# A change to a kernel

A Trainium2 kernel in raw Bass. Each change is traced through the code before it is run; then its result is given, and at the end why.

## The inputs

From the reference program:

~~~python
D_MODEL = 1024
BATCH = 1
SEQ = 256
DEPTH = 2
CHUNK = 64
CONV_CH = 512
CONV_WIDTH = 3
GLA_HEADS = 4
GLA_DK = 64
GLA_DV = 128
GLA_KW = GLA_HEADS * GLA_DK
GLA_VW = GLA_HEADS * GLA_DV
GATE_RANK = 16
GATE_NORMALIZER = 16.0
GATE_LOG_MIN = -1.0
MIX_WIDTH = CONV_CH + GLA_VW
IN_WIDTH = 3 * CONV_CH + 2 * GLA_KW + 2 * GLA_VW + GATE_RANK
IN_SPLITS = (
    CONV_CH,
    2 * CONV_CH,
    3 * CONV_CH,
    3 * CONV_CH + GLA_KW,
    3 * CONV_CH + 2 * GLA_KW,
    3 * CONV_CH + 2 * GLA_KW + GLA_VW,
    3 * CONV_CH + 2 * GLA_KW + 2 * GLA_VW,
)
D_FF = 2816
N_EXPERTS = 8
TOP_K = 2
D_FF_EXPERT = 2816
N_DENSE = (DEPTH + 1) // 2
N_MOE = DEPTH // 2
DEEPNORM_ALPHA = (2.0 * DEPTH) ** 0.25
DEEPNORM_BETA = (8.0 * DEPTH) ** -0.25
LN_EPS = 1e-5
RMS_EPS = 1e-6
N_A = DEPTH // 2
N_B = DEPTH - N_A
PLE_DIM = 256
FOX_HEADS = 16
FOX_HEAD_DIM = D_MODEL // FOX_HEADS
FOX_IN = 3 * D_MODEL + FOX_HEADS
FOX_GATE_BIAS = 3.0
MLA_HEADS = 16
QK_NOPE_DIM = 128
BLOCK_Q = 128
def setup_inputs(seed=0):
    out = dict(first_inputs(seed))
    for name, value in second_inputs(seed + 1).items():
        if name != "x":
            out[name + "_2"] = value
    return out
def setup_inputs(seed=0):
    import zlib
    import numpy as np
    out = dict(_drawn_inputs(seed))
    spreads = {}
    factors = {'gk_b': 8.0,
     'gla_norm_w': 5.828,
     'ple_b_gate_2': 8.0,
     'fox_b_f_2': 44.576,
     'mla_q_norm_2': 8.0,
     'kv_norm_2': 8.0}
    for name, (base, spread) in spreads.items():
        noise = np.random.default_rng([zlib.crc32(name.encode()), seed]).standard_normal(out[name].shape)
        drawn = base * np.exp(spread * noise) if base else spread * noise
        out[name] = __import__('jax').numpy.asarray(drawn.astype(out[name].dtype))
    for name, factor in factors.items():
        out[name] = (out[name] * factor).astype(out[name].dtype)
    return out
~~~

## The kernel

This version passes the check below. Parts that the changes do not touch are left out, as marked.

~~~python
from contextlib import ExitStack
from functools import partial
import numpy as np
import concourse.bass as bass
from concourse import mybir
F32 = mybir.dt.float32
F32R = mybir.dt.float32r
U32 = mybir.dt.uint32
ALU = mybir.AluOpType
ACT = mybir.ActivationFunctionType
AX = mybir.AxisListType
P = 128
S = 256
T = S // P
D = 1024
KD = D // P
# ... lines 17 to 39 left out
FOX_H = 16
# ... lines 41 to 49 left out
RW = 2
RD = 2
WSLOT = 4096
DSLOT = 2048
NEED_WIDE = 16
# ... lines 55 to 179 left out
def build(nc, I, out):
# ... lines 181 to 200 left out
    with ExitStack() as ctx:
        def sb(name, cols, dt=F32, rows=P):
            return ctx.enter_context(nc.sbuf_tensor(name, [rows, cols], dt))
        def sem(name):
            return ctx.enter_context(nc.semaphore(name))
        G = ctx.enter_context(nc.psum_tensor("G", [P, 2, 512], F32))
        TB = ctx.enter_context(nc.psum_tensor("TB", [P, 2, 512], F32))
        A = ctx.enter_context(nc.psum_tensor("A", [P, 4, 512], F32))
        wide = [sb(f"wide{i}", WSLOT) for i in range(RW)]
# ... lines 210 to 233 left out
        def split_tensor(name, cols, at):
            return nc.alloc_sbuf_tensor_at(name, [P, cols], F32R, offset=at)
        uh = split_tensor("u_hi", KD * S, arena_at)
        ul = split_tensor("u_lo", KD * S, arena_at + 4 * 2048)
# ... lines 238 to 240 left out
        hth = split_tensor("hidden_hi", 2 * S, hT_at)
        htl = split_tensor("hidden_lo", 2 * S, hT_at + 4 * 2 * S)
# ... lines 243 to 309 left out
        fkz = area(BIG + 6144, FOX_H, S)
        krz = area(3072, 2, S)
        ncT = area(BIG + 14336, S)
        fls = area(BIG + 14624, T, FOX_H)
        flt = area(BIG + 14656, T, FOX_H)
        qnw = area(BIG + 14688, QLORA)
        kvnw = area(BIG + 15072, KVLORA)
        bfrow = area(BIG + 15328, FOX_H)
# ... lines 318 to 363 left out
        wide_full = [sem(f"wide_full{i}") for i in range(RW)]
        wide_full2 = [sem(f"wide_full2_{i}") for i in range(RW)]
# ... lines 366 to 394 left out
        gla_kv = sem("gla_chunk_states")
        gla_state = sem("gla_states_ready")
        gla_out = sem("gla_heads_out")
        gla_squares = sem("gla_squares_summed")
        gla_normed = sem("gla_heads_normed")
        gla_silu = sem("gla_silu_ready")
        gla_y = sem("gla_half_ready")
        gla_z = sem("conv_terms_ready")
# ... lines 403 to 408 stand in the diff
        hi_ready = sem("hi_ready")
        lo_ready = sem("lo_ready")
        up_used = sem("up_used")
        down0_used = sem("down0_used")
        moe_full = [sem(f"moe_full{j}") for j in range(WIDE_RING)]
        moe_down_full = [sem(f"moe_down_full{j}") for j in range(DOWN_RING)]
        moe_used = sem("moe_piece_used")
        moe_silu = sem("moe_silu_ready")
# ... lines 417 to 459 left out
        def raw_piece(n, at):
# ... lines 461 to 465 left out
            return (wide[(n.w + j // 4) % RW][:, (j % 4) * 1024:(j % 4 + 1) * 1024], moe_full[j % WIDE_RING], j, WIDE_RING)
# ... lines 467 to 498 left out
        def _(sp):
            released = []
            state_w = {"w": 0}
            def wait_slot(half=1):
                w = state_w["w"]
                if w >= RW:
                    s, v = released[w - RW]
# ... lines 506 to 508 left out
            def fill(view_k, kt, cols, freed_by):
                w = state_w["w"]
                dst = wide[w % RW][:, 0:kt * cols].rearrange("p (k c) -> p k c", k=kt)
                cut = (kt + 1) // 2
                wait_slot(0)
                sp.dma_start(dst[:, 0:cut], view_k[:, 0:cut]).then_inc(wide_full[w % RW], 16)
                wait_slot()
                sp.dma_start(dst[:, cut:kt], view_k[:, cut:kt]).then_inc(wide_full2[w % RW], 16)
# ... lines 517 to 526 left out
            def fill_ada(l):
# ... lines 528 to 531 left out
                for h, k in enumerate(GROUP_0_WIDE):
                    w = state_w["w"]
                    wait_slot(h % 2)
                    full = (wide_full, wide_full2)[h % 2]
                    sp.dma_start(wide[w % RW][:, h % 2 * ADA_COLS:(h % 2 + 1) * ADA_COLS], ada_row(l, 0, k)) \
                        .then_inc(full[w % RW], 16)
# ... lines 538 to 544 left out
            def mixer_half(l, c, half, n):
# ... lines 546 to 549 left out
                rows = slice(4 * half, 4 * half + 4)
                sp.dma_start(wide[w % RW][:, :].rearrange("p (k c) -> p k c", k=KD)[:, rows], v[:, rows]) \
                    .then_inc((wide_full, wide_full2)[half][w % RW], 16)
# ... lines 553 to 555 left out
            def load_up(slot, gate, up, at):
                gv = wide[slot][:, :].rearrange("p (k h f) -> p k h f", k=KD, h=2)
                sp.dma_start(gv[:, :, 0], kview(gate)[:, :, bass.ds(at, FU)]).then_inc(wide_full[slot], 16)
                sp.dma_start(gv[:, :, 1], kview(up)[:, :, bass.ds(at, FU)]).then_inc(wide_full2[slot], 16)
# ... lines 560 to 562 left out
            for kind, arg, n, _ in steps:
# ... lines 564 to 580 left out
                elif kind == "ffn":
                    gate, up, dn = swiglu(arg)
                    def step_in(j, c):
                        if j >= RW:
                            sp.wait_ge(lo_ready, up_pieces(c - RW, 3) + n.lo)
                        load_up((n.w + j) % RW, gate, up, c * FU)
# ... lines 587 to 596 left out
                    for c in range(3):
                        if c < RW:
# ... lines 599 to 606 left out
                    for c in range(RW, NU):
                        released.append((lo_ready, n.lo + up_pieces(c, 3)))
                    state_w["w"] += NU - RW
                elif kind == "moe":
                    gates, ups, dns = I["moe_w_gate"][0], I["moe_w_up"][0], I["moe_w_down"][0]
                    sp.wait_ge(ada_used, ADA_ROWS * DEPTH)
                    def load_piece(p, at):
                        what, e, u, q = PIECES[at]
                        dst, full, j, ring = raw_piece(n, at)
# ... lines 616 to 618 left out
                        if what == "down":
                            row = u * WCOLS + q * P
                            sp.dma_start(dst, dns[2 * p + e, row:row + P, :]).then_inc(full, 16)
                        elif what == "both":
                            halves = dst.rearrange("p (k h f) -> p k h f", k=2, h=2)
                            for h, part in enumerate((gates, ups)):
                                sp.dma_start(halves[:, :, h], kview(part[2 * p + e])[:, 2 * q:2 * q + 2, u * WCOLS:FF]) \
                                    .then_inc(full, 16)
                        else:
                            part = (gates if what == "gate" else ups)[2 * p + e]
                            sp.dma_start(dst.rearrange("p (k f) -> p k f", k=2),
                                         kview(part)[:, 2 * q:2 * q + 2, u * WCOLS:(u + 1) * WCOLS]).then_inc(full, 16)
# ... lines 631 to 640 left out
                    for half in range(2):
                        released[half - RW] = (lo_ready, n.lo + (PAIRS - 1) * PAIR + UP_PIECES[84 + 4 * half - 1] + 1)
                elif kind == "kvdown":
                    fill(kview(I["kv_w_down_2"]), KD, KVLORA + ROPE, (g_done, n.g + 2))
                elif kind == "fox":
# ... lines 646 to 648 left out
                    fill(v[:, :, 3 * D:3 * D + FOX_H], KD, FOX_H, (g_done, n.g + 14))
# ... lines 650 to 668 left out
        def _(pe):
# ... lines 670 to 675 left out
            def wide_ready(w):
                pe.wait_ge(wide_full[w % RW], NEED_WIDE * (w // RW + 1))
                pe.wait_ge(wide_full2[w % RW], NEED_WIDE * (w // RW + 1))
            def slot(w, kt, cols):
                return wide[w % RW][:, 0:kt * cols].rearrange("p (k c) -> p k c", k=kt)
            def mm(o, lhsT, rhs, start, stop):
                return nc.tensor.matmul(o, lhsT, rhs, start=start, stop=stop, skip_group_check=True)
            def tok(t):
                return slice(t * P, (t + 1) * P)
            def project(g, t, aT, kt, rhs_of, cols):
                open_g(g)
                for k in range(kt):
                    last = mm(G[:, g % 2, 0:cols], aT[:, k, tok(t)], rhs_of(k), k == 0, k == kt - 1)
                return last.then_inc(g_done, 1)
            def project_T(g, lhs_of, aT, kt):
                open_g(g)
                for k in range(kt):
                    last = mm(G[:, g % 2, 0:S], lhs_of(k), aT[:, k, :], k == 0, k == kt - 1)
# ... lines 694 to 733 left out
            uhv = uh[:, :].rearrange("p (k s) -> p k s", k=KD)
            ulv = ul[:, :].rearrange("p (k s) -> p k s", k=KD)
            hthv = hth[:, :].rearrange("p (f s) -> p f s", f=2)
            htlv = htl[:, :].rearrange("p (f s) -> p f s", f=2)
            def mm3(o, a_hi, a_lo, b_hi, b_lo, start, stop):
                mm(o, a_hi, b_hi, start, False)
                mm(o, a_hi, b_lo, False, False)
                return mm(o, a_lo, b_hi, False, stop)
# ... lines 742 to 745 left out
            def linear(n, chunks, act_hi, act_lo, kpp, open_chunk, out_of, done, per_bank, turned=(), second_half=None, between=None):
                for c in range(chunks):
                    for q in range(4):
                        pe.wait_ge(lo_ready, n.lo + 4 * c + q + 1)
                        if q == 0:
                            open_chunk(c)
                        hi = l_hi[q % 2][:, :].rearrange("p (k c) -> p k c", k=kpp)
                        lo = l_lo[q % 2][:, :].rearrange("p (k c) -> p k c", k=kpp)
                        if second_half and c == 0 and q < 2:
                            head_products(n, q, second_half, act_hi, act_lo, out_of)
                            continue
                        for kk in range(kpp):
                            k = kpp * q + kk
                            for b in range(2):
                                o = out_of(c, b)
                                start, stop = k == 0, k == 4 * kpp - 1
                                if c in turned:
                                    for f in range(2):
                                        at = slice((2 * b + f) * P, (2 * b + f + 1) * P)
                                        last = mm3(o[:, f * S:(f + 1) * S], hi[:, kk, at], lo[:, kk, at],
                                                   act_hi[:, k, :], act_lo[:, k, :], start and f == 0, stop)
                                else:
                                    last = mm3(o, act_hi[:, k, tok(b)], act_lo[:, k, tok(b)], hi[:, kk, :], lo[:, kk, :],
                                               start, stop)
                                if stop and (per_bank or b):
                                    last.then_inc(done, 1)
                        if q < 3:
                            last.then_inc(lin_used, 1)
                        if between:
                            between(c, q)
# ... lines 776 to 1083 left out
            def run_all(n, i):
# ... lines 1085 to 1094 left out
                def down_product(e, u):
# ... lines 1096 to 1098 left out
                    for q in range(unit_chunks(u)):
                        at = PIECE_AT["down", e, u, q]
                        pe.wait_ge(lo_ready, i * PAIR + (n.lo + at + 1))
                        for t in range(T):
                            for half in range(2):
                                cols = slice(half * 512, half * 512 + 512)
                                rows = slice(q * S + t * P, q * S + t * P + P)
                                last = mm3(A[:, 2 * t + half, :], all_hi[:, rows], all_lo[:, rows], w_hi[at % RING][:, cols],
# ... lines 1107 to 1132 left out
            def ada_product(row, k, bank):
                for j in range(4):
                    last = mm(bank[32 * j:32 * j + 32, :], condT[:, k:k + 1].to_broadcast([P, 32]),
# ... lines 1136 to 1140 left out
            def ada_spread_rows(group, banks, js=range(4)):
                pe.wait_ge(ada_rows_ready, group + 1)
                for j in js:
# ... lines 1144 to 1147 left out
                    mm(banks[j % len(banks)], ones[32 * j:32 * j + 1, :], ada_rows[32 * j:32 * j + 1, :], True, True) \
                        .then_inc(ada_spread, 1)
            def kv_up(n, c):
                w = n.w + 2 * c
                wide_ready(w)
                wr = wide[w % RW][:, :].rearrange("p (k h d) -> p k h d", k=2, h=8)
# ... lines 1154 to 1160 left out
            for index, (kind, arg, n, before) in enumerate(steps):
                if kind == "ada":
                    pe.wait_ge(g_read, n.g) if n.g else None
                    if arg == 0:
                        pe.wait_ge(s_c, 16)
                        pe.wait_ge(one_ready, 1)
                        for k in range(KD):
                            last = mm(TB[:, 0, k:k + 1], c_row[:, tok(k)], one, True, True)
                        last.then_inc(c_turned, 1)
                        pe.wait_ge(cond_ready, 1)
                    for k in range(KD):
                        if k in GROUP_0_WIDE:
                            h = GROUP_0_WIDE.index(k)
                            w = n.w + h // 2
                            pe.wait_ge((wide_full, wide_full2)[h % 2][w % RW], NEED_WIDE * (w // RW + 1))
                            ada_product(wide[w % RW][:, h % 2 * ADA_COLS:(h % 2 + 1) * ADA_COLS], k, G[:, 0, :])
# ... lines 1177 to 1214 left out
                elif kind == "gla":
                    pe.wait_ge(t_evac, n.tg)
                    def low_product():
                        pe.wait_ge(gla_low_lo, arg + 1)
                        for k in range(KD):
                            cols = slice(k * RANK, (k + 1) * RANK)
                            last = mm3(A[0:RANK, 0, 0:S], low_hi[:, cols], low_lo[:, cols], uhv[:, k, :], ulv[:, k, :],
                                       k == 0, k == KD - 1)
                        last.then_inc(gla_low, 1)
                    def logits():
                        pe.wait_ge(s_gla, 64 * (arg + 1))
                        pe.wait_ge(gla_low_T, arg + 1)
                        for t in range(T):
                            o = A[:, 1, t * KW:(t + 1) * KW]
                            mm(o, ones[0:1, :], gkb[0:1, :], True, False)
                            last = mm(o, glowT[0:RANK, tok(t)], gkw2[0:RANK, :], False, True)
                        last.then_inc(gla_logit, 1)
                    def decay_sums():
                        pe.wait_ge(gla_gk, arg + 1)
                        for t in range(T):
                            for a in range(2):
                                last = mm(A[:, 0, t * 4 + a * 2:t * 4 + a * 2 + 2], gk[:, t, tok(a)], C("chunks"), True, True)
                        last.then_inc(gla_dec, 1)
                    def running_sums(t):
# ... lines 1239 to 1241 left out
                        mm(bank[:, 0:KW], C("cum"), gk[:, t, :], True, True)
                        mm(bank[:, KW:2 * KW], C("suffix"), gk[:, t, :], True, True).then_inc(gla_cum, 1)
# ... lines 1244 to 1251 left out
                    def scores():
                        pe.wait_ge(gla_turns, 2 * (arg + 1))
                        for f in range(2):
                            r = slice(DK * f, DK * f + DK)
                            for j in range(2 * T):
                                a, t = divmod(j, T)
                                last = mm(A[:, f, tok(j)], gkT[r, a, tok(t)], gqT[r, a, tok(t)], True, True)
                            last.then_inc(gla_scores, 1)
                    def chunk_state(c):
# ... lines 1261 to 1265 left out
                        t, r = c // 2, slice(CHUNK * (c % 2), CHUNK * (c % 2) + CHUNK)
                        for a in range(2):
                            last = mm(A[:, c % 2, a * KW:(a + 1) * KW], proj[r, t, C_K + a * P:C_K + (a + 1) * P],
                                      proj[r, t, C_V + a * KW:C_V + (a + 1) * KW], True, True)
                        last.then_inc(gla_kv, 1)
                    def heads_out(t):
                        pe.wait_ge(gla_state, 2 * arg + t + 1)
                        bank = A[:, 1 - t, :]
                        for h in range(HEADS):
                            mm(bank[:, tok(h)], stm[:, h % 2, T * (h // 2) + t, :],
                               proj[:, t, C_V + h * DV:C_V + (h + 1) * DV], h == 0, False)
                        for f in range(2):
                            c = 2 * t + f
                            if c:
                                q = slice(CHUNK * f, CHUNK * f + CHUNK)
                                for a in range(2):
                                    last = mm(bank[q, a * KW:(a + 1) * KW],
# ... lines 1283 to 1285 left out
                    def conv_sum(t):
# ... lines 1287 to 1289 left out
                        mm(o, C("shift1"), z1[:, t, :], True, False)
                        if t:
                            mm(o, C("cross1"), z1[:, t - 1, :], False, False)
                            mm(o, C("cross2"), proj[:, t - 1, C_H:C_H + CONV], False, False)
                        mm(o, C("shift2"), proj[:, t, C_H:C_H + CONV], False, True).then_inc(gla_conv, 1)
                    def between(c, q):
# ... lines 1296 to 1328 left out
                    linear(n, 6, uhv, ulv, 2, open_banks(n), gla_bank, g_done, True, between=between)
                elif kind in ("out1", "out2"):
                    pe.wait_ge(t_evac, n.tg)
                    pe.wait_ge(acc_free, n.free)
                    if kind == "out1":
                        layer = arg[1]
                        def between(c, q):
# ... lines 1336 to 1339 left out
                        out_product(n, 2, uhv, ulv, 2, lambda c, b: A[:, 2 * b + c, :], between if arg[0] == "w_out" else None)
# ... lines 1341 to 1346 left out
                elif kind == "moe":
# ... lines 1348 to 1350 left out
                    full = pe.value_load(crowded[0:1, 0:1], min_val=0, max_val=1)
                    with pe.If(full == 0):
# ... lines 1353 to 1358 left out
                elif kind == "router":
# ... lines 1360 to 1362 left out
                    for k in range(KD):
                        cols = slice(k * EXPERTS, (k + 1) * EXPERTS)
                        last = mm3(G[0:EXPERTS, n.g % 2, 0:S], rout_hi[:, cols], rout_lo[:, cols], uhv[:, k, :], ulv[:, k, :],
# ... lines 1366 to 1373 left out
                    for t in range(T):
                        g = n.g + 2 + t
                        open_g(g)
                        last = mm(G[:, g % 2, 0:EXPERTS], C("tri"), member[:, t, :], True, t == 0)
                        if t:
                            mm(G[:, g % 2, 0:EXPERTS], ones, member[:, 0, :], False, True)
                            mm(G[:, g % 2, EXPERTS:2 * EXPERTS], ones, member[:, 0, :], True, False)
                            last = mm(G[:, g % 2, EXPERTS:2 * EXPERTS], ones, member[:, 1, :], False, True)
                        last.then_inc(g_done, 1)
                elif kind == "kvdown":
                    pe.wait_ge(t_evac, n.tg)
                    wide_ready(n.w)
                    wv = slot(n.w, KD, KVLORA + ROPE)
                    for t in range(T):
                        project(n.g + t, t, uT, KD, lambda k: wv[:, k, :], KVLORA + ROPE)
                    pe.wait_ge(dve_ready, n.dve + 3)
                    transposes(n.tg, [ckv[:, t, tok(k)] for k in range(2) for t in range(T)])
                    transposes(n.tg + 1, [krd[:, t, :] for t in range(T)])
# ... lines 1392 to 1407 stand in the diff
                    for t in range(T):
                        o = TB[0:FOX_H, n.tg % 2, tok(t)]
                        last = mm(o, fls[:, t, :], C("tri"), True, t == 0)
                        if t:
                            last = mm(o, fls[:, 0, :], ones, False, True)
                    last.then_inc(t_done, 1)
                    pe.wait_ge(t_evac, n.tg + 1)
                    pe.wait_ge(g_read, n.g + 14)
                    def fox_scores(o, t, h):
                        mm(o, fqT[:, h // 2, tok(t)], fkz[:, h, 0:P * (t + 1)], True, False)
                        return mm(o, ident[:, h:h + 1].to_broadcast([P, P]), ncT[:, 0:P * (t + 1)], False, True)
                    attention(n, n.g + 14, n.tg + 1, n.act + 2, fox_scores, FOX_D)
                elif kind == "mla":
                    pe.wait_ge(t_evac, n.tg)
                    wide_ready(n.w + 1)
                    wv = slot(n.w + 1, KD, QLORA)
                    pe.wait_ge(acc_free, n.free)
                    for t in range(T):
                        for k in range(KD):
                            last = mm(A[:, t, 0:QLORA], uT[:, k, tok(t)], wv[:, k, :], k == 0, k == KD - 1)
# ... lines 1428 to 1433 left out
                    for c in range(4):
                        wide_ready(n.w + 3 + c)
                        wr = wide[(n.w + 3 + c) % RW][:, 0:12 * (NOPE + ROPE)].rearrange(
# ... lines 1437 to 1448 left out
                    def mla_scores(o, t, h):
                        mm(o, qnT[:, h, tok(t)], knT[:, h, 0:P * (t + 1)], True, False)
                        return mm(o, qrT[:, h // 2, tok(t)], krz[:, h % 2, 0:P * (t + 1)], False, True)
                    attention(n, n.g + 48, n.tg + 6, n.act + 2, mla_scores, VH)
                elif kind == "ple":
                    linear(n, 2, uhv, ulv, 2, open_banks(n), linear_bank, g_done, True, second_half=second_half)
# ... lines 1455 to 1459 left out
                    wide_ready(n.w + 2)
                    wv = slot(n.w + 2, 2, D)
                    for t in range(T):
                        for half in range(2):
                            for k in range(2):
                                last = mm(A[:, 2 * t + half, :], pT[:, k, tok(t)],
# ... lines 1466 to 1468 left out
        def _(act):
# ... lines 1470 to 1476 left out
            def evac(tg, dst, cols=4 * P, rows=P, func=ACT.Copy, scale=1.0):
# ... lines 1478 to 1502 left out
            def linear(n, pieces, done=None, done_of=None, ring=(l_hi[0][:, :], l_hi[1][:, :]), slots=range(6)):
                for p in pieces:
                    c, q = divmod(p, 4)
                    w = n.w + slots[c]
                    if q % 2 == 0:
                        half = wide_full2 if q else wide_full
                        act.wait_ge(half[w % RW], NEED_WIDE * (w // RW + 1))
                    depth = len(ring)
                    if p >= depth:
                        last_c, last_q = divmod(p - depth, 4)
                        if last_q == 3:
                            act.wait_ge(done, done_of(last_c))
                        else:
                            act.wait_ge(lin_used, n.lin + 3 * last_c + last_q + 1)
                    nc.scalar.activation(ring[p % depth], wide[w % RW][:, q * 1024:(q + 1) * 1024], ACT.Copy) \
                        .then_inc(hi_ready, 1)
            def gather_rows(group, bank):
# ... lines 1520 to 1522 left out
                nc.scalar.activation(ada_rows[:, :], bank, ACT.Copy).then_inc(ada_rows_ready, 1)
            def rounder(n, past, third_free, by_tile=False):
                def piece(j, c, q):
                    if q < 4:
                        w = n.w + j
                        act.wait_ge(wide_full[w % RW], ring_count((c - j) + past, w, RW, NEED_WIDE))
                        act.wait_ge(wide_full2[w % RW], ring_count((c - j) + past, w, RW, NEED_WIDE))
                        raw = wide[w % RW][:, q * 1024:(q + 1) * 1024]
# ... lines 1531 to 1548 left out
                    nc.scalar.activation(to[:, :], raw, ACT.Copy).then_inc(hi_ready, 1)
                return piece
            def run_packed(n):
                def round_piece(p, at):
                    raw, full, _, _ = raw_piece(n, at)
                    loaded, per_pair = raw_loads(at)
                    act.wait_ge(full, p * per_pair + loaded)
                    nc.scalar.activation(w_hi[at % RING][:, :], raw, ACT.Copy).then_inc(hi_ready, 1)
# ... lines 1557 to 1561 left out
                def turned(p, e, u):
# ... lines 1563 to 1565 left out
                    nc.scalar.activation(hth[:, 0:cols], TB[:, unit % 2, 0:cols], ACT.Copy).then_inc(moe_hi, 1)
                def back(p):
# ... lines 1568 to 1570 left out
                    nc.scalar.activation(put_back.rearrange("p e s -> p (e s)"), TB[:, 1, :], ACT.Copy) \
                        .then_inc(moe_back, 1)
                def outputs(p, e):
                    if p or e:
                        act.wait_ge(moe_scattered, 2 * (2 * p + e))
                    nc.scalar.activation(packed_out, A[:, 2 * e:2 * e + 2, :].rearrange("p h c -> p (h c)"), ACT.Copy) \
                        .then_inc(moe_packed, 1)
                def gathered(p, j):
                    act.wait_ge(moe_gathered, 8 * p + 2 * j + 1)
                    nc.scalar.activation(uh[:, :].rearrange("p (e k s) -> p k e s", e=2, k=KD)[:, 2 * j:2 * j + 2],
                                         A[:, 0, :].rearrange("p (k e s) -> p k e s", k=2, e=2), ACT.Copy) \
# ... lines 1582 to 1618 left out
            def run_all(n, i):
                def round_piece(at):
                    raw, full, _, _ = raw_piece(n, at)
                    loaded, per_pair = raw_loads(at)
                    act.wait_ge(full, i * per_pair + loaded)
                    act.wait_ge(moe_used, i * PAIR + (at + 1))
                    nc.scalar.activation(w_hi[at % RING][:, :], raw, ACT.Copy).then_inc(hi_ready, 1)
# ... lines 1626 to 1638 left out
                def turned(e, u):
                    act.wait_ge(moe_turned, i * (2 * UNITS) + (e * UNITS + u + 1))
                    for b in range(unit_chunks(u) // 2):
                        last = nc.scalar.activation(all_hi[:, b * 512:(b + 1) * 512], TB[:, b, :], ACT.Copy)
# ... lines 1643 to 1651 left out
            def run_dense(n):
# ... lines 1653 to 1656 left out
                def turned(j, c):
                    act.wait_ge(t_done, c + (n.tg + 1))
                    nc.scalar.activation(hth[:, :], TB[:, (n.tg + j) % 2, :], ACT.Copy).then_inc(act_ready, 1)
                def turned_tile(t):
                    tg = n.tg + NU - 1 + t
                    act.wait_ge(t_done, tg + 1)
                    at = (slice(None), slice(None), slice(t * P, (t + 1) * P))
                    nc.scalar.activation(hth[:, :].rearrange("p (f s) -> p f s", f=2)[at],
                                         TB[:, tg % 2, :].rearrange("p (f s) -> p f s", f=2)[at], ACT.Copy) \
# ... lines 1666 to 1692 left out
            def read_bank(g, dst, cols):
                act.wait_ge(g_done, g + 1)
                nc.scalar.activation(flat(dst), G[:, g % 2, 0:cols], ACT.Copy).then_inc(g_read, 1)
# ... lines 1696 to 1703 left out
            for index, (kind, arg, n, before) in enumerate(steps):
# ... lines 1705 to 1707 left out
                elif kind == "ada":
                    gather_rows(3 * arg, G[:, 0, :])
                    act.wait_ge(s_low, 16 * (arg + 1))
                    nc.scalar.activation(low_hi[:, :], low_raw, ACT.Copy).then_inc(gla_low_hi, 1)
                elif kind in ("trs8", "trs16"):
# ... lines 1713 to 1716 left out
                    elif next_kind:
                        linear(m, range(2))
                    groups = 4 if kind == "trs16" else 2
                    dst = (yh if kind == "trs16" else uh)[:, :].rearrange("p (k s) -> p k s", k=4 * groups)
                    for i in range(T * groups):
                        t, j = turn_order(i, groups, before)
                        act.wait_ge(t_done, n.tg + i + 1)
                        nc.scalar.activation(dst[:, 4 * j:4 * j + 4, t * P:(t + 1) * P],
                                             TB[:, (n.tg + i) % 2, :].rearrange("p (k s) -> p k s", k=4), ACT.Copy) \
                            .then_inc(act_ready, 1)
                elif kind in ("out1", "out2"):
                    chunks = 2 if kind == "out1" else 4
                    for p in range(2, 4 * chunks):
                        c, q = divmod(p, 4)
                        w = n.w + c
                        if q % 2 == 0:
                            act.wait_ge((wide_full2 if q else wide_full)[w % RW], NEED_WIDE * (w // RW + 1))
# ... lines 1734 to 1737 left out
                        nc.scalar.activation(out_tiles(c == chunks - 1, q)[0][:, :],
                                             wide[w % RW][:, q * 1024:(q + 1) * 1024], ACT.Copy).then_inc(hi_ready, 1)
                elif kind == "tr8":
                    if plan[index + 1][0] == "mla":
                        kv_read(n, 0)
                    for i in range(2 * T):
                        t, j = divmod(i, 2)
                        act.wait_ge(t_done, n.tg + i + 1)
                        nc.scalar.activation(uT[:, 4 * j:4 * j + 4, t * P:(t + 1) * P],
                                             TB[:, (n.tg + i) % 2, :].rearrange("p (k s) -> p k s", k=4), ACT.Copy) \
                            .then_inc(t_evac, 1)
                elif kind == "gla":
# ... lines 1750 to 1767 left out
                    nc.scalar.activation(glowT[0:RANK, :], A[0:RANK, 0, 0:S], ACT.Copy).then_inc(gla_low_T, 1)
                    for p in range(2, 24):
                        linear(n, (p,), g_done, lambda c: n.g + 2 * c + 2)
# ... lines 1771 to 1778 left out
                        if p == 9:
                            for bank, dst in enumerate((gqT, gkT)):
                                act.wait_ge(gla_turned, 2 * arg + bank + 1)
                                nc.scalar.activation(flat(dst), A[:, bank, :], ACT.Copy).then_inc(gla_turns, 1)
# ... lines 1783 to 1794 left out
                    if arg == 0:
                        act.wait_ge(s_rout, 16)
                        nc.scalar.activation(rout_hi[:, :], routw[:, :], ACT.Copy).then_inc(rout_hi_ready, 1)
                elif kind == "ffn":
                    run_dense(n)
                elif kind == "moe":
                    act.wait_ge(dve_ready, n.dve)
                    full = act.value_load(crowded[0:1, 0:1], min_val=0, max_val=1)
                    with act.If(full == 0):
# ... lines 1804 to 1807 left out
                elif kind == "router":
                    act.wait_ge(src_ready, n.src)
                    for t in range(T):
                        nc.scalar.activation(l_hi[t][:, :], src[:, t, :], ACT.Copy).then_inc(moe_src_hi, 1)
                    act.wait_ge(dve_ready, n.dve + 1)
                    nc.scalar.activation(e2, gap, ACT.Exp).then_inc(act_ready, 1)
                elif kind == "kvdown":
                    for t in range(T):
                        act.wait_ge(g_done, n.g + t + 1)
                        sum_squares(n.g + t, t, 0, KVLORA, sg[:, t * KVLORA:(t + 1) * KVLORA], True)
                    evac(n.tg, ckvT)
# ... lines 1819 to 1824 stand in the diff
                    attention(n.tg + 1, 0)
                elif kind == "mla":
                    for t in range(T):
                        act.wait_ge(dq_done, t + 1)
                        nc.scalar.activation(hbuf[:, t * QLORA:(t + 1) * QLORA], A[:, t, 0:QLORA], ACT.Square,
                                             accum_out=ssq[:, t, 0:1]).then_inc(act_ready, 1)
                    kv_read(n, 1)
                    evac(n.tg, cqT[:, 0:2, :])
# ... lines 1833 to 1841 left out
                elif kind == "ple":
                    linear(n, range(2, 8), g_done, lambda c: n.g + 2 * c + 2)
# ... lines 1844 to 1913 left out
        def _(dve):
# ... lines 1915 to 1926 left out
            def log_sigmoid(g, scratch, cols, a):
                dve.wait_ge(act_ready, a)
                V.scalar_tensor_tensor(out=scratch, in0=G[:, g % 2, 0:cols], scalar=0.0, in1=scratch,
                                       op0=ALU.min, op1=ALU.subtract).then_inc(g_read, 1)
# ... lines 1931 to 1935 left out
            def rope(dst, lo, hi, cos, sin, t1):
# ... lines 1937 to 1939 left out
                link(V.tensor_tensor(dst[0], dst[0], t1, ALU.subtract))
# ... lines 1941 to 1968 left out
            def weighted(n, at, t, b, fox):
                width, size = (FOX_D, 8) if fox else (VH, 4)
                heads = slice(b * size, (b + 1) * size)
# ... lines 1972 to 1977 left out
            def linear_rest(n, c, q, slots=range(6)):
                at = q % 2
                dve.wait_ge(hi_ready, n.lo + 4 * c + q + 1)
                V.tensor_tensor(l_lo[at][:, :], wide[(n.w + slots[c]) % RW][:, q * 1024:(q + 1) * 1024],
                                l_hi[at][:, :].bitcast(F32), ALU.subtract).then_inc(lo_ready, 1)
# ... lines 1983 to 1989 left out
            def linear(n, chunks, evac, slots=range(6), between=None):
                for c in range(chunks + 1):
                    for q in range(4):
                        if c < chunks and (c or q >= 2):
                            linear_rest(n, c, q, slots)
                        if q == 1 and c and evac:
                            for b in range(2):
                                dve.wait_ge(g_done, n.g + 2 * (c - 1) + b + 1)
                                evac(c - 1, b).then_inc(g_read, 1)
                        if between:
                            between(c, q)
            def resters(n, units, past, by_tile=False):
                def piece(j, c, q):
                    to = q
                    if q < 4:
                        raw = wide[(n.w + j) % RW][:, q * 1024:(q + 1) * 1024]
# ... lines 2006 to 2012 left out
                    V.tensor_tensor(w_lo[to][:, :], raw, w_hi[to][:, :].bitcast(F32), ALU.subtract).then_inc(lo_ready, 1)
                return piece
            def run_packed(n):
                def rest(p, at):
                    dve.wait_ge(hi_ready, n.lo + p * PAIR + at + 1)
                    V.tensor_tensor(w_lo[at % RING][:, :], raw_piece(n, at)[0], w_hi[at % RING][:, :].bitcast(F32),
                                    ALU.subtract).then_inc(lo_ready, 1)
# ... lines 2020 to 2023 left out
                def turned(p, e, u):
# ... lines 2025 to 2027 left out
                    V.tensor_tensor(htl[:, 0:cols], TB[:, unit % 2, 0:cols], hth[:, 0:cols].bitcast(F32),
                                    ALU.subtract).then_inc(moe_lo, 1)
# ... lines 2030 to 2097 left out
            def run_all(n, i):
                def rest(at):
                    dve.wait_ge(hi_ready, i * PAIR + (n.lo + at + 1))
                    V.tensor_tensor(w_lo[at % RING][:, :], raw_piece(n, at)[0], w_hi[at % RING][:, :].bitcast(F32),
                                    ALU.subtract).then_inc(lo_ready, 1)
# ... lines 2103 to 2139 left out
            def run_dense(n):
# ... lines 2141 to 2148 left out
                def turned_tile(t):
# ... lines 2150 to 2152 left out
                    V.tensor_tensor(htl[:, :].rearrange("p (f s) -> p f s", f=2)[at],
                                    TB[:, tg % 2, :].rearrange("p (f s) -> p f s", f=2)[at],
                                    hth[:, :].rearrange("p (f s) -> p f s", f=2)[at].bitcast(F32),
                                    ALU.subtract).then_inc(t_evac, 1)
# ... lines 2157 to 2189 left out
            def lower_half(kind, n, i, groups, before=None):
# ... lines 2191 to 2195 left out
                V.tensor_tensor(lo[at], TB[:, (n.tg + i) % 2, :].rearrange("p (k s) -> p k s", k=4),
                                hi[at].bitcast(F32), ALU.subtract).then_inc(t_evac, 1)
# ... lines 2198 to 2279 left out
            for index, (kind, arg, n, before) in enumerate(steps):
                if kind == "start":
                    V.memset(one, 1.0).then_inc(one_ready, 1)
                elif kind == "ada":
# ... lines 2284 to 2286 left out
                    V.tensor_tensor(low_lo[:, :], low_raw, low_hi[:, :].bitcast(F32), ALU.subtract).then_inc(gla_low_lo, 1)
# ... lines 2288 to 2294 left out
                elif kind == "gla":
                    def gates():
                        dve.wait_ge(gla_log, arg + 1)
                        terms = lsg.rearrange("p t c -> p (t c)")
                        link(V.scalar_tensor_tensor(out=terms, in0=A[:, 1, :], scalar=0.0, in1=terms,
                                                    op0=ALU.min, op1=ALU.subtract))
# ... lines 2301 to 2314 left out
                    def states(c):
                        dve.wait_ge(gla_kv, 3 * arg + c + 1)
                        dve.wait_ge(gla_dec_ready, arg + 1)
                        for f in range(2):
                            r = slice(DK * f, DK * f + DK)
# ... lines 2320 to 2354 left out
                    def between(c, q):
# ... lines 2356 to 2398 left out
                    def read_out(c, b):
# ... lines 2400 to 2412 left out
                    linear(n, 6, read_out, between=between)
                    if arg == 0:
                        dve.wait_ge(rout_hi_ready, 1)
                        V.tensor_tensor(rout_lo[:, :], routw[:, :], rout_hi[:, :].bitcast(F32), ALU.subtract) \
# ... lines 2417 to 2432 left out
                elif kind == "moe":
                    dve.wait_ge(dve_ready, n.dve)
                    full = dve.value_load(crowded[0:1, 0:1], min_val=0, max_val=1)
                    with dve.If(full == 0):
# ... lines 2437 to 2442 left out
                elif kind in ("out1", "out2"):
                    def between(c, q):
# ... lines 2445 to 2449 left out
                    for p in range(2, 4 * chunks):
# ... lines 2451 to 2453 left out
                        V.tensor_tensor(lo[:, :], wide[(n.w + c) % RW][:, q * 1024:(q + 1) * 1024], hi[:, :].bitcast(F32),
                                        ALU.subtract).then_inc(lo_ready, 1)
                        if arg[0] == "w_out":
                            between(c, q)
# ... lines 2458 to 2465 left out
                elif kind == "router":
                    def source_low(t):
                        dve.wait_ge(moe_src_hi, t + 1)
                        V.tensor_tensor(l_lo[t][:, :], src[:, t, :], l_hi[t][:, :].bitcast(F32), ALU.subtract) \
# ... lines 2470 to 2477 left out
                    V.tensor_tensor(gap, top8[:, :, 1], top8[:, :, 0], ALU.subtract).then_inc(dve_ready, 1)
# ... lines 2479 to 2526 left out
                elif kind == "fox":
                    def read_out(c, b):
                        if c < 2:
                            at = 4 * c + 2 * b
                            return V.tensor_scalar(flat(fqT[:, at:at + 2, :]), linear_bank(c, b), FOX_D ** -0.5, None,
                                                   ALU.mult)
                        if c < 4:
                            at = 2 * (4 * (c - 2) + 2 * b)
                            pair = linear_bank(c, b).rearrange("p (a s) -> p a s", a=2)
                            for odd in range(2):
                                last = V.tensor_scalar(fkz[:, at + odd:at + odd + 3:2, :], pair,
# ... lines 2538 to 2545 stand in the diff
                    dve.wait_ge(g_read, n.g + 14)
                    attention(n, n.g + 14, n.tg + 1, 0, True)
                    V.tensor_copy(nmax[0:1, 0:1], rinv[0:1, 0, 0:1]).then_inc(src_ready, T)
                elif kind == "mla":
                    for t in range(T):
                        mean_eps(t, 1, QLORA, n.act + 1 + t)
                    for t in range(T):
                        dve.wait_ge(pool_ready, n.pool + t + 1)
# ... lines 2554 to 2558 left out
                    for c in range(4):
                        heads = slice(4 * c, 4 * c + 4)
# ... lines 2561 to 2574 left out
                elif kind == "ple":
                    dve.wait_ge(s_ple, 32 * (arg + 1))
                    linear(n, 2, lambda c, b: V.tensor_tensor(gt[:, b, c * 512:(c + 1) * 512], linear_bank(c, b),
# ... lines 2578 to 2598 left out
~~~

## The check

Each version is built for the chip and then run in the instruction-level simulator with its race detector on. The run must end, and the outputs must be finite and agree with the reference within bounds. A version can fail by a data race, a semaphore race, a deadlock, NaN or inf, wrong values, a read of memory that it has not written, or a refusal by the build. The simulator fills memory that was never written with NaN and refuses most reads of bytes that still belong to an earlier tile.

## Change 1, to the kernel above

~~~diff
--- before.py
+++ after.py
@@ -403,6 +403,8 @@
         gla_conv = sem("conv_sums")
         gla_conv_read = sem("conv_sums_read")
         s_ln = sem("ln_params_loaded")
+        gate_hi_ready = sem("fox_gate_hi_ready")
+        gate_lo_ready = sem("fox_gate_lo_ready")
         s_attn = sem("attn_params_loaded")
         s_ple = sem("ple_params_loaded")
         s_out = sem("out_stored")
@@ -1392,16 +1394,16 @@
                 elif kind == "fox":
                     pe.wait_ge(t_evac, n.tg)
                     linear(n, 6, uhv, ulv, 2, open_banks(n), linear_bank, g_done, True, turned=(0, 1, 2, 3))
-                    wide_ready(n.w + 6)
+                    pe.wait_ge(gate_lo_ready, 1)
                     pe.wait_ge(s_attn, 48)
-                    wv6 = slot(n.w + 6, KD, FOX_H)
                     for t in range(T):
                         g = n.g + 12 + t
                         open_g(g)
                         mm(G[:, g % 2, 0:FOX_H], ones[0:1, :], bfrow[0:1, :], True, False)
                         for k in range(KD):
-                            mm(G[:, g % 2, 0:FOX_H], uhv[:, k, tok(t)].bitcast(F32), wv6[:, k, :], False, False)
-                            last = mm(G[:, g % 2, 0:FOX_H], ulv[:, k, tok(t)].bitcast(F32), wv6[:, k, :], False, k == KD - 1)
+                            cols = slice(k * FOX_H, (k + 1) * FOX_H)
+                            last = mm3(G[:, g % 2, 0:FOX_H], uhv[:, k, tok(t)], ulv[:, k, tok(t)], hth[:, cols], htl[:, cols],
+                                       False, k == KD - 1)
                         last.then_inc(g_done, 1)
                     pe.wait_ge(dve_ready, n.dve + 2)
                     pe.wait_ge(g_read, n.g + 12)
@@ -1819,6 +1821,10 @@
                     evac(n.tg + 1, krT, S)
                 elif kind == "fox":
                     linear(n, range(2, 24), g_done, lambda c: n.g + 2 * c + 2)
+                    w = n.w + 6
+                    for full in (wide_full, wide_full2):
+                        act.wait_ge(full[w % RW], NEED_WIDE * (w // RW + 1))
+                    nc.scalar.activation(hth[:, 0:KD * FOX_H], wide[w % RW][:, 0:KD * FOX_H], ACT.Copy).then_inc(gate_hi_ready, 1)
                     for t in range(T):
                         log_gate(n.g + 12 + t, flt[:, t, :], FOX_H)
                     evac(n.tg, ncT[0:FOX_H, :], S, FOX_H, ACT.Copy, -1.0)
@@ -2538,8 +2544,13 @@
                                                        C("chunks")[:, odd:odd + 1], None, ALU.mult)
                             return last
                         return V.tensor_copy(fv[:, b, (c - 4) * 512:(c - 3) * 512], linear_bank(c, b))
+                    def gate_rest(c, q):
+                        if (c, q) == (6, 0):
+                            dve.wait_ge(gate_hi_ready, 1)
+                            V.tensor_tensor(htl[:, 0:KD * FOX_H], wide[(n.w + 6) % RW][:, 0:KD * FOX_H],
+                                            hth[:, 0:KD * FOX_H].bitcast(F32), ALU.subtract).then_inc(gate_lo_ready, 1)
                     V.memset(ncT, 0.0)
-                    linear(n, 6, read_out)
+                    linear(n, 6, read_out, between=gate_rest)
                     for t in range(T):
                         log_sigmoid(n.g + 12 + t, flt[:, t, :], FOX_H, n.act + 1 + t)
                         V.tensor_copy(fls[:, t, :], flt[:, t, :]).then_inc(dve_ready, 1)
~~~

### Trace

1. The hunks, in order.
- Two new semaphores, `gate_hi_ready` and `gate_lo_ready`.
- PE, fox: `wide_ready(n.w + 6)` becomes `pe.wait_ge(gate_lo_ready, 1)`. The view `wv6` goes. Two F32 products per k become one `mm3` over `uhv`, `ulv`, `hth[:, cols]`, `htl[:, cols]`, into the same G bank.
- ACT, fox: after pieces 2..23, two waits on the slot of `n.w + 6`, then a Copy of 128 columns of `wide` into `hth` with an increment of `gate_hi_ready`.
- DVE, fox: `gate_rest` at (6, 0) writes `htl` = `wide` − `hth` and increments `gate_lo_ready`; `linear` receives it as `between`.

2. Sizes and layout. KD·FOX_H = 8·16 = 128 columns. `hth` and `htl` have 2·S = 512 columns each, and `htl` starts 4·2·S = 2048 bytes after `hth`, exactly past its end. The slot is filled through `wide[w % RW][:, 0:kt * cols].rearrange("p (k c) -> p k c", k=kt)`, so k sits at columns 16k to 16k+15. The PE takes `slice(k * FOX_H, (k + 1) * FOX_H)`: k=0 gives 0:16, k=4 gives 64:80, k=7 gives 112:128. Every column read is one that ACT and DVE wrote.

3. Does ACT read a filled slot? `fill` sends k 0..3 on `wide_full` and k 4..7 on `wide_full2`. ACT waits on both with `NEED_WIDE * (w // RW + 1)`, the value the removed `wide_ready` used. Each wait is the full 16 of its own DMA, which the Trainium skill's DMA page requires before all data counts as landed. DVE waits on neither, but its `gate_hi_ready` wait follows ACT's Copy, whose increment fires on completion after those waits. The read of `wide` by DVE is therefore ordered behind both DMAs.

4. Can the slot be refilled under ACT or DVE? The fill carries `(g_done, n.g + 14)` as its release. The fourteenth count comes from the gate product of t=1, which PE issues after `gate_lo_ready`. That increment comes from the DVE subtract, itself after the ACT Copy. So a refill follows both new readers, and the release needs no new term. ACT's waits on `wide_full` and `wide_full2` also precede any further increment of them.

5. Is there a cycle among ACT, DVE, PE and SP? ACT's last ordinary piece is p=23: p−2 = 21 is (5, 1), so it waits on `lin_used`, which PE increments after quarter (5, 1). For that PE needs `lo_ready` through (5, 1) and open banks. DVE gives those: the evacuation of chunk 3 at c=4, q=1, and rest (5, 1); the evacuation of chunk 4 at c=5, q=1, and rests (5, 2) and (5, 3) also come before (6, 0). ACT then waits for the fill of slot `n.w + 6`, which reuses the slot of `n.w + 4`. The exact release of that chunk is in lines left out; whether it is counted by rests or by products, chunk 4 is finished with by work that does not need (6, 0).

6. What does DVE hold up while it waits at (6, 0)? The evacuation of chunk 5 is at c=6, q=1, hence after the subtract. Chunk 5's own products need banks freed by chunk 3's evacuation, already done. PE finishes chunk 5 and waits for `gate_lo_ready`; DVE, fed by ACT, increments it and then evacuates chunk 5; PE's `open_g(n.g + 12)` follows. ACT's `log_gate` comes after its Copy and waits on nothing earlier. The chain runs one way.

7. Does `between` really fire at (6, 0)? `linear` loops `for c in range(chunks + 1)`, so c goes 0..6 with chunks=6. `if between: between(c, q)` stands outside the evac condition. At (0, 0), (3, 2) and (5, 3) the function does nothing; at (6, 0) it runs once. One increment meets a wait for 1 on each new semaphore, provided fox occurs once. The existing constant `pe.wait_ge(s_attn, 48)` carries no layer index, and `n.tg`-style offsets do not enter the new waits; N_A = 1 agrees.

8. Older readers of `hth` and `htl`. Earlier products on PE read them in the dense and MoE steps. ACT's fox pieces wait on `g_done` of fox chunks (p=5 waits for chunk 0 at p−2 = 3), and the TensorE page says matmuls complete in program order, so all earlier PE reads are over. DVE writes `htl` after its own `g_done` waits in the evacuations. An earlier DVE read of `hth` was followed by increments that PE consumed before fox, so ACT is behind it too. Later writers come after PE work that follows the gate product.

9. Does another live tensor share the bytes at `hT_at`? Its value and the aliases around it are in lines left out, so overlap with fox's or kvdown's live areas cannot be checked from the print. `fkz`, `ncT`, `fls` and `flt` are placed by BIG offsets, and nothing printed puts `hT_at` among them. This stays the open risk.

10. Operands. `mm3` takes F32R on both sides, as the non-turned branch of `linear` does with the same activation slices as stationary. The moving side is [128, 16], the output [128, 16] in one bank. The bias product opens with start True; all later products have start False and the same quadrants and columns, so they add under the PSUM page's rule. The last of the third product at k=7 has stop and carries `g_done`. ACT writes F32R from F32 in SBUF; DVE reads `hth` through `.bitcast(F32)`, with both inputs over all 128 partitions, so they start in the same quadrant.

11. Values. Before, the activation halves multiplied the F32 weight. Now the sum is hi·hi + hi·lo + lo·hi; only lo·lo is lost, a second-order residue, as in every other `mm3` projection. DVE's subtract takes the same `wide` data as ACT's Copy. The bias is still added once.

12. Names. In ACT, `w` and `full` are already locals of the engine function; the printed helpers that use these names assign their own. In PE, `cols` is already assigned at that level by the router branch. No printed closure picks up a stale value.

13. Weighing. No deadlock, missing wait or layout fault follows from the printed lines. The riskiest new access is PE's read of `hth` and `htl`, closed by `pe.wait_ge(gate_lo_ready, 1)` behind `dve.wait_ge(gate_hi_ready, 1)`; the remaining doubt is the unseen placement `hT_at`. The forecast is that the version passes.

Verdict before the run: it passes the check (chance of passing: 82 in 100).

### Result

The version passed the check. It also gave the right result on a Trainium2 chip.

## Why change 1 passed

A near version failed with a data race:

~~~text
RaceCondition: Single-core race (core 0)
READ(wide0) without proper synchronization with prior op WRITE(wide0) that updates wide_full2_0 to 400, but this READ only waited on wide_full2_0 >= 384. The prior op is SDMA packets on HWDGE queue of SP (qSPDynamicHW) engines 0,1,2,3,4,5,6,7,8,9,10,11,12,13,14,15 (#720 on engine 0).
Prior Instruction I-1509 :  SP DMACopy wait:S[lo_ready]>=744 out=[dt.float32@wide0_set+64:[[4096, 128], [16, 4], [1, 16]]] in=[dt.float32@in_fox_w_in_2_set+1584128:[[3088, 128], [395264, 4], [1, 16]]] queue=qSPDynamicHW mode=Copy oob_is_err=True cce_op=AluOpType.bypass single_packet=False ant_dge_precooked=True  update:S[wide_full2_0]+=16
[cut]
~~~

From that version to this one:

~~~diff
--- before.py
+++ after.py
@@ -1823,5 +1823,6 @@
                     linear(n, range(2, 24), g_done, lambda c: n.g + 2 * c + 2)
                     w = n.w + 6
-                    act.wait_ge(wide_full[w % RW], NEED_WIDE * (w // RW + 1))
+                    for full in (wide_full, wide_full2):
+                        act.wait_ge(full[w % RW], NEED_WIDE * (w // RW + 1))
                     nc.scalar.activation(hth[:, 0:KD * FOX_H], wide[w % RW][:, 0:KD * FOX_H], ACT.Copy).then_inc(gate_hi_ready, 1)
                     for t in range(T):
~~~

The gate weights reach `wide` in two DMAs: `fill` sends `dst[:, 0:cut]` with `wide_full` and `dst[:, cut:kt]` with `wide_full2`, where cut = 4 of 8. The ACT Copy reads all 128 columns, so it needs both halves landed. The lines that keep it right are `for full in (wide_full, wide_full2):` and `act.wait_ge(full[w % RW], NEED_WIDE * (w // RW + 1))`. DVE's subtract also reads the slot, but only after `gate_hi_ready`, so ACT's two waits cover it; PE no longer reads the slot, and waits on `gate_lo_ready`.

The near version waited on `wide_full` alone. Its message names a write to `wide0_set+64`, shape `[16, 4], [1, 16]`: columns 64 to 127, k 4 to 7, the second half. That DMA raises `wide_full2_0` to 400, while the read "only waited on wide_full2_0 >= 384", the previous use of the slot. The part of the message shown, which is cut, does not name the reading instruction; it is likely ACT's Copy into `hth`. Before the change, PE's `wide_ready(n.w + 6)` gave both waits.

The rule comes from the code's two-semaphore fill, and from the Trainium skill's DMA page: once a DMA's own full increment has arrived, its data has landed.

The trace in hindsight. The forecast was right. Step 3 decided it: both waits precede the Copy, and DVE's read is chained behind it by `gate_hi_ready`. This is the very point where the near version failed. Step 4's release also recounts: gate products are groups `n.g + 12` and `n.g + 13`, so a count of `n.g + 14` follows both.

Step 7 is loose at "provided fox occurs once", resting on N_A = 1, which the inputs print gives. Step 5 left chunk 4's release, and step 9 the placement `hT_at`, to left-out lines; the pass settles both for the simulator, and the correct chip result agrees for that run. Step 8 assumed earlier DVE reads of `hth` were ordered by increments and waits that are only partly printed.

To carry over. When a read of a buffer moves to another engine, and the buffer is filled by several DMAs with separate semaphores, check that the new first reader is ordered behind every one of them that covers its columns, and that each further reader is ordered behind them too.
